# A change to a kernel

A Trainium2 kernel in raw Bass. Each change is traced through the code before it is run; then its result is given, and at the end why.

## The inputs

From the reference program:

~~~python
D_MODEL = 1024
BATCH = 1
SEQ = 1024
DEPTH = 2
CHUNK = 64
N_MEM = 256
N_HEADS = 4
HEAD_DIM = 64
BRANCH_W = N_HEADS * HEAD_DIM
N_BRANCH = 4
Q_BLOCK = 128
ROPE_BASE = 10000.0
N_EXPERTS = 16
N_GROUPS = 4
EXPERTS_PER_GROUP = N_EXPERTS // N_GROUPS
TOP_K = 2
D_EXPERT = 512
DEEPNORM_ALPHA = (2.0 * DEPTH) ** 0.25
DEEPNORM_BETA = (8.0 * DEPTH) ** -0.25
LN_EPS = 1e-5
GN_EPS = 1e-6
MASK_VALUE = -1e30
FOX_FORGET_BIAS = 2.0
COL_SIZES = (
    BRANCH_W, BRANCH_W, BRANCH_W, N_HEADS,
    BRANCH_W, BRANCH_W, BRANCH_W, BRANCH_W,
    BRANCH_W, BRANCH_W, BRANCH_W, BRANCH_W,
    BRANCH_W,
    N_BRANCH * D_MODEL,
)
SPLIT_POINTS = tuple(int(v) for v in np.cumsum(COL_SIZES)[:-1])
N_IN = int(sum(COL_SIZES))
FOX_F_COL = 3 * BRANCH_W
kernel_name = 'hybrid_fox_retnet_hgrn2_mem_moe_deepnorm'
_drawn_inputs = setup_inputs
def setup_inputs(seed: int = 0) -> dict:
    key = jax.random.key(seed)
    ks = jax.random.split(key, 16)
    nrm = jax.random.normal
    f32 = jnp.float32
    x = nrm(ks[0], (BATCH, SEQ, D_MODEL), f32)
    mem = nrm(ks[1], (BATCH, N_MEM, D_MODEL), f32)
    w_in = nrm(ks[2], (DEPTH, D_MODEL, N_IN), f32) * D_MODEL ** -0.5
    b_in = 0.02 * nrm(ks[3], (DEPTH, N_IN), f32)
    b_in = b_in.at[:, FOX_F_COL:FOX_F_COL + N_HEADS].add(FOX_FORGET_BIAS)
    w_mem_kv = nrm(ks[4], (DEPTH, D_MODEL, 2 * BRANCH_W), f32) * D_MODEL ** -0.5
    hgrn_lb = 1.0 + 0.1 * nrm(ks[5], (DEPTH, BRANCH_W), f32)
    hgrn_norm_g = 1.0 + 0.1 * nrm(ks[6], (DEPTH, HEAD_DIM), f32)
    w_branch = nrm(ks[7], (DEPTH, N_BRANCH, BRANCH_W, D_MODEL), f32) * (BRANCH_W ** -0.5) * DEEPNORM_BETA
    w_out = nrm(ks[8], (DEPTH, D_MODEL, D_MODEL), f32) * (D_MODEL ** -0.5) * DEEPNORM_BETA
    ln_g = 1.0 + 0.1 * nrm(ks[9], (DEPTH, 2, D_MODEL), f32)
    ln_b = 0.02 * nrm(ks[10], (DEPTH, 2, D_MODEL), f32)
    w_router = nrm(ks[11], (D_MODEL, N_EXPERTS), f32) * D_MODEL ** -0.5
    b_router = 0.01 * nrm(ks[12], (N_EXPERTS,), f32)
    w_e_in = nrm(ks[13], (DEPTH, N_EXPERTS, D_MODEL, 2 * D_EXPERT), f32) * D_MODEL ** -0.5
    w_e_out = nrm(ks[14], (DEPTH, N_EXPERTS, D_EXPERT, D_MODEL), f32) * (D_EXPERT ** -0.5) * DEEPNORM_BETA
    return {'x': x, 'mem': mem, 'w_in': w_in, 'b_in': b_in, 'w_mem_kv': w_mem_kv,
            'hgrn_lb': hgrn_lb, 'hgrn_norm_g': hgrn_norm_g, 'w_branch': w_branch, 'w_out': w_out,
            'ln_g': ln_g, 'ln_b': ln_b, 'w_router': w_router, 'b_router': b_router,
            'w_e_in': w_e_in, 'w_e_out': w_e_out}
def setup_inputs(seed=0):
    import zlib
    import numpy as np
    out = dict(_drawn_inputs(seed))
    spreads = {}
    factors = {'hgrn_lb': 3.127}
    for name, (base, spread) in spreads.items():
        noise = np.random.default_rng([zlib.crc32(name.encode()), seed]).standard_normal(out[name].shape)
        drawn = base * np.exp(spread * noise) if base else spread * noise
        out[name] = __import__('jax').numpy.asarray(drawn.astype(out[name].dtype))
    for name, factor in factors.items():
        out[name] = (out[name] * factor).astype(out[name].dtype)
    return out
~~~

## The kernel

This version passes the check below. Parts that the changes do not touch are left out, as marked.

~~~python
from contextlib import ExitStack
import concourse.bass as bass
from concourse import mybir
F32 = mybir.dt.float32
I32 = mybir.dt.int32
U32 = mybir.dt.uint32
F16 = mybir.dt.float16
BF16 = mybir.dt.bfloat16
ALU = mybir.AluOpType
ACT = mybir.ActivationFunctionType
AX = mybir.AxisListType
P = 128
LAYERS = 2
NEXT = LAYERS - 1
T = 1024
D = 1024
NT = T // P
KD = D // P
H = 4
HD = 64
BW = H * HD
# ... lines 22 to 25 left out
E = 16
NG = 4
EPG = E // NG
FE = 512
KF = FE // P
HALF = 512
ALPHA = (2.0 * LAYERS) ** 0.25
# ... lines 33 to 36 left out
SX = 2.0 ** 4
SW = 2.0 ** 10
UN = 1.0 / (SX * SW)
SPARE = 2
NAT = 5
WSTEP = 2.0 ** 12
C_FQ, C_FK, C_FV, C_FF = 0, BW, 2 * BW, 3 * BW
C_RQ = 3 * BW + H
C_HF = C_RQ + 4 * BW
C_MQ = C_HF + 4 * BW
# ... lines 47 to 53 stand in the diff
OUT_U = GATE_U + GATES
GW = 2 * P
GROUPS = 4 * GATES
PRE = 2
ORDER = (0, 1, 3, 2)
# ... lines 59 to 62 left out
ATT = H + 1
CONST = {}
_at = 0
# ... lines 66 to 72 stand in the diff
def trunk(nc, x, mem, w_in, b_in, w_mem_kv, hgrn_lb, hgrn_norm_g, w_branch, w_out, ln_g, ln_b,
          w_router, b_router, w_e_in, w_e_out, consts, chunk_mask, out):
    with ExitStack() as ctx:
# ... lines 76 to 79 left out
        per = {}
        def sem(name, per_layer=0):
            s = ctx.enter_context(nc.semaphore(name))
            per[name] = per_layer
            return s
# ... lines 85 to 92 stand in the diff
        RA = sb("RA", [P, 8 * T])
        RC = sb("RC", [P, 8 * T])
        W = [sb(f"W{i}", [P, 8 + SPARE, HALF]) for i in range(2)]
        WK = sb("WK", [P, 4096])
        BR = sb("BR", [P, N_NAT])
# ... lines 98 to 115 left out
        tab = sb("tab", [1, TAB_W], U32)
        tabf = sb("tabf", [P, TAB_W])
        PA, PB, PC, PD = pb("PA"), pb("PB"), pb("PC"), pb("PD")
        def co(name):
            a, b = CONST[name]
            return CO[:, a:b]
        ident = co("ident")
# ... lines 123 to 138 left out
        cb = [OT[:, i * T:(i + 1) * T] for i in (1, 2, 5, 6)]
        lnp = [BR[:, 0:D], BR[:, D:2 * D], RA[:, 5 * D:6 * D], RA[:, 7 * D:8 * D]]
        zeros = RA[:, 7 * D:8 * D]
        x2 = [OT[:, i * D:(i + 1) * D] for i in range(NT)]
# ... lines 143 to 160 stand in the diff
        def heads(ap, n=H):
            return ap.rearrange("p (h d) -> p h d", h=n)
        def by_bank(psum, n, c0=0):
            return psum[:, :, c0:c0 + 2 * n].rearrange("p a (j d) -> p j a d", j=2)
# ... lines 165 to 170 left out
        def over(ap, n):
            return ap.unsqueeze(2).to_broadcast([ap.shape[0], ap.shape[1], n])
        c_ld = sem("c_ld")
        x0_ld = sem("x0_ld")
        zero_ok = sem("zero_ok")
# ... lines 176 to 184 stand in the diff
        lb_v = sem("lb_v")
        lb_a = sem("lb_a")
        par_ld = sem("par_ld", 6 * 16)
# ... lines 188 to 280 left out
        row_ld = sem("row_ld")
        row_tr = sem("row_tr")
        row_hi = sem("row_hi")
        row_lo = sem("row_lo")
        wei_ld = [sem(f"wei_ld{k}") for k in range(KD)]
        wei_used = sem("wei_used")
        weo_ld = [sem(f"weo_ld{k}") for k in range(KF)]
# ... lines 288 to 294 stand in the diff
        ei_lo = sem("ei_lo")
        eo_hi = sem("eo_hi")
        eo_lo = sem("eo_lo")
        y_ev = sem("y_ev")
        y_st = sem("y_st")
        y_ld = [sem(f"y_ld{i}", 2 * 16) for i in range(4)]
        f_ms = sem("f_ms", NT)
        f_nrm = sem("f_nrm", NT)
# ... lines 303 to 308 stand in the diff
            if t < NT:
                return XS[:, part, :, t * P:(t + 1) * P]
            return memS[:, part, :, (t - NT) * P:(t - NT + 1) * P]
# ... lines 312 to 326 left out
        def loads(eng, i):
            at_ = TAB_C + 1 + i if isinstance(i, int) else i + (TAB_C + 1)
            return eng.value_load(tab[0:1, bass.ds(at_, 1)], min_val=0, max_val=LAYERS * E)
# ... lines 330 to 347 left out
        def _(sp):
            def load_unit(at, l, u):
# ... lines 350 to 354 left out
                if GATE_U <= u < OUT_U:
                    n, c0 = ORDER[(u - GATE_U) // 4], (u - GATE_U) % 4 * GW
# ... lines 357 to 365 left out
                if u == 0:
                    c0, n, src = 0, 2 * BW, w_mem_kv
                elif u in (1, 2, 3):
                    c0, n = {1: (C_FQ, 2 * BW), 2: (C_MQ, BW), 3: (C_FV, BW + H)}[u]
                    src = w_in
                elif u < GATE_U:
                    c0, n, src = C_RQ + (u - 4) * HALF, HALF, w_in
                else:
                    c0, n, src = (u - OUT_U) * HALF, HALF, w_out
# ... lines 375 to 378 left out
            first = lambda s, n: n
# ... lines 380 to 393 left out
            with sp.Fori(0, LAYERS) as l:
# ... lines 395 to 398 left out
                for i, src in enumerate((ln_g, ln_b)):
                    sp.dma_start(lnp[i], src[l, 0:1, :].to_broadcast([P, D])).then_inc(lnp_ld, 16)
                sp.wait_ge(x0_ld, 16)
                for i in range(4):
                    sp.wait_ge(x2_st[i], at(x2_st[i], 16))
                    sp.sem_inc(passed, 1)
                sp.wait_ge(mix_ok, at(mix_ok, 16))
                e0 = l * E
                for t in range(NT + 3):
# ... lines 408 to 410 left out
                    if t == 1:
                        for k in range(KD):
                            sp.wait_ge(ei_lo, e0 * KD + (k + 1))
                            sp.dma_start(WEI[:, k, :], w_e_in[l, 0, k * P:(k + 1) * P, :]).then_inc(wei_ld[k], 16)
                    if t == NT:
                        sp.wait_ge(o_mm, at(o_mm, NT))
                        for k in range(KF):
                            sp.wait_ge(eo_lo, e0 * KF + (k + 1))
                            sp.dma_start(WEO[:, k, :], w_e_out[l, 0, k * P:(k + 1) * P, :]).then_inc(weo_ld[k], 16)
                        for i, src in enumerate((ln_g, ln_b)):
                            sp.dma_start(lnp[2 + i], src[l, 1:2, :].to_broadcast([P, D])).then_inc(ln2_ld, 16)
                    if t >= 3:
# ... lines 423 to 463 stand in the diff
                        sp.wait_ge(f_ms, at(f_ms, t - 3))
                    sp.dma_start(x2[t], y_sum[t * P:(t + 1) * P, :]).then_inc(y_ld[t % 4], 16)
            for i in range(4):
                sp.wait_ge(x2_st[i], LAYERS * per[x2_st[i].name] + 16)
        @block.gpsimd
        def _(pool):
# ... lines 470 to 480 left out
            with pool.Fori(0, LAYERS) as l:
                at = lambda s, n: l * per[s.name] + n
                pool.wait_ge(par_ld, at(par_ld, 48))
                pool.sem_inc(passed, 1)
                pool.dma_start(BR[:, :], b_in[bass.ds(l, 1), C_FV:C_MQ].to_broadcast([P, N_NAT])).then_inc(par_ld, 16)
                pool.dma_start(ngain[:, :], hgrn_norm_g[bass.ds(l, 1), :].to_broadcast([P, HD])).then_inc(par_ld, 16)
                pool.dma_start(omlb[:, :], keep_rate[bass.ds(l, 1), :].to_broadcast([P, BW])).then_inc(par_ld, 16)
                for t in range(NT):
                    pool.wait_ge(h_var, at(h_var, t + 1))
                    nc.gpsimd.tensor_tensor(st[:, 8:12], st[:, 4:8], co("mhalf"), ALU.pow).then_inc(h_rstd, 1)
# ... lines 491 to 526 stand in the diff
                    add_rows(i - 1)
                add_rows(before_last)
                add_rows(last)
                with pool.If(l < LAYERS - 1):
                    bias_rows(NEXT)
                pool.wait_ge(f_x2, at(f_x2, NT))
                pool.sem_inc(passed, 1)
        @block.scalar
        def _(act):
# ... lines 536 to 551 left out
            def evict_qk(at, j):
                c, half = qk_part(j)
                act.wait_ge(pj, at(pj, j + 1))
                nc.scalar.activation(qkT[:, c, half * HALF:(half + 1) * HALF], PA[:, j % 2, :], ACT.Identity,
                                     bias=bT[:, c:c + 1], scale=UN).then_inc(pj_a, 1)
            def copy_kv(at, j):
                act.wait_ge(pj, at(pj, j + 1))
                nc.scalar.activation(MKV[:, j, :], PA[:, j % 2, 0:BW], ACT.Copy, scale=UN).then_inc(pj_a, 1)
            first = lambda s, n: n
            for i in range(MT + NT):
# ... lines 562 to 564 left out
                nc.scalar.activation(in_part(0, nat_tile(i)), flat(nat_bank(i)).rearrange("p (k q) -> p k q", k=8),
                                     ACT.Copy, scale=SX).then_inc(nat_a, 1)
# ... lines 567 to 572 left out
            nc.scalar.activation(WRS[:, 0, :, :], wr[:, :, :], ACT.Copy, scale=SW).then_inc(wr_hi, 1)
            act.wait_ge(lb_v, 1)
            nc.scalar.activation(WK[0:1, 3072:3072 + 2 * BW], WK[0:1, 2048:2048 + 2 * BW], ACT.Exp).then_inc(lb_a, 1)
            act.wait_ge(nat_v, NT + MT)
            act.dma_start(mem_t, RA[:, 0:KD * N_MEM].bitcast(F16)).then_inc(mt_st, 16)
# ... lines 578 to 585 stand in the diff
            with act.Fori(0, LAYERS) as l:
                at = lambda s, n: l * per[s.name] + n
                for j in range(8, 16):
# ... lines 589 to 697 left out
                def gate_tanh(g):
                    u, place, n, d, c, half = gate(g)
# ... lines 700 to 740 left out
                e0 = l * E
                for t in range(NT + 1):
                    if t < NT:
# ... lines 744 to 747 left out
                        act.wait_ge(wei_ld[t], (e0 + 1) * 16)
                        nc.scalar.activation(EIS[:, 0, t, :], WEI[:, t, :], ACT.Copy, scale=SW).then_inc(ei_hi, 1)
                    if t >= 1:
                        act.wait_ge(x1_tr, at(x1_tr, t))
                        nc.scalar.activation(X1S[:, 0, :, :], flat(PC).rearrange("p (k q) -> p k q", k=KD), ACT.Copy,
                                             scale=SX).then_inc(x1_hi, 1)
                act.wait_ge(rt_v, at(rt_v, 1))
                nc.scalar.activation(m12[:, 1, :], m12[:, 1, :], ACT.Exp).then_inc(rt_a, 1)
                for k in range(KF):
                    act.wait_ge(weo_ld[k], (e0 + 1) * 16)
                    nc.scalar.activation(EOS[:, 0, k, :], WEO[:, k, :], ACT.Copy, scale=SW).then_inc(eo_hi, 1)
                act.wait_ge(tab_ok, at(tab_ok, 1))
                act.sem_inc(passed, 1)
                before_last = act.value_load(tab[0:1, TILES + 2:TILES + 3], min_val=E - 2, max_val=TILES - 3)
                last = before_last + 1
                g0 = act.value_load(tab[0:1, TILES + 1:TILES + 2], min_val=0, max_val=TILES)
                def ei_high(i, before):
                    for k in range(KD):
                        act.wait_ge(wei_ld[k], (before + 1) * 16)
                        act.wait_ge(wei_used, (g0 + i) * KD + (k + 1))
                        nc.scalar.activation(EIS[:, 0, k, :], WEI[:, k, :], ACT.Copy, scale=SW).then_inc(ei_hi, 1)
                def eo_high(i, before):
                    for k in range(KF):
                        act.wait_ge(weo_ld[k], (before + 1) * 16)
                        act.wait_ge(weo_used, (g0 + i) * KF + (k + 1))
# ... lines 773 to 790 stand in the diff
                        ei_high(i + 1, c1)
                    store_rows(i - 1)
                    hidden_high(i)
                    with act.If(c0 < c1):
# ... lines 795 to 799 left out
                row_high(1)
                with act.If(loads(act, 0) < loads(act, 1)):
                    ei_high(1, e0 + 1)
# ... lines 803 to 809 stand in the diff
                    ei_high(2, c1)
                store_rows(0, False)
                hidden_high(1)
                with act.If(c0 < c1):
# ... lines 814 to 820 left out
                c0, c1 = loads(act, before_last), loads(act, last)
# ... lines 822 to 867 left out
        def _(v):
            tt, ts, stt = nc.vector.tensor_tensor, nc.vector.tensor_scalar, nc.vector.scalar_tensor_tensor
# ... lines 870 to 876 left out
            def low_part(dst, src, scale, high):
                return stt(dst, src, scale, high, ALU.mult, ALU.subtract)
# ... lines 879 to 885 left out
            first = lambda s, n: n
# ... lines 887 to 914 left out
            with v.Fori(0, LAYERS) as l:
# ... lines 916 to 964 left out
                def softmax_max_mem(t):
# ... lines 966 to 972 left out
                    ts(nm[:, b, 4:8], nm[:, b, 0:4], -QK_SCALE, None, ALU.mult).then_inc(mx_ok, 1)
# ... lines 974 to 976 left out
                def normalize(g):
                    v.wait_ge(rs_cp, at(rs_cp, g + 1))
                    v.wait_ge(pv_mm, at(pv_mm, g // 2 * 3 + g % 2 + 3))
                    tt(ON[:, 0, :], PD[:, 0, 0:BW], RSB[g % 2], ALU.mult).then_inc(o_ev, 1)
                def att_low(t, branch):
                    v.wait_ge(ot_hi, at(ot_hi, 2 * t + (branch == 3) + 1))
                    hi, lo = (OTS[:, i, 2 * branch:2 * branch + 2, t * P:(t + 1) * P] for i in range(2))
                    low_part(lo, ON[:, 0, :].rearrange("p (j q) -> p j q", j=2), SX, hi).then_inc(ot_cp, 1)
                    v.drain()
                def evict_half(x):
                    u, t, j = half_of(x)
                    if u >= 6:
# ... lines 989 to 995 stand in the diff
                    cs = co("cos")[:, t * 32:(t + 1) * 32].unsqueeze(1).to_broadcast([P, 16, 32])
                    tt(A4.rearrange("p (h d) -> p h d", h=16),
                       RN[:, t, 0:HALF].rearrange("p (h d) -> p h d", h=16), cs, ALU.mult)
# ... lines 999 to 1005 left out
                    tt(heads(KDC[t % 2]), heads(ROT[:, BW:2 * BW]), over(co("kdec"), HD), ALU.mult).then_inc(r_rot, 1)
# ... lines 1007 to 1161 left out
                e0 = l * E
# ... lines 1163 to 1195 left out
                def t3(ap, n=NT):
                    return ap.rearrange("p (t e) -> p t e", t=n)
                pr, s1, s2, both, idx = (te(i) for i in range(5))
                both = both[:, 0:NT * E // 2].bitcast(BF16)
                small = WK[:, 3072:4096]
                m8, mi, gm = small[:, 0:NT], small[:, 16:16 + NT], small[:, 32:32 + NT * NG]
# ... lines 1202 to 1232 left out
                cnt, ntl, cum, base = (small[:, 128 + 16 * i:144 + 16 * i] for i in range(4))
# ... lines 1234 to 1237 left out
                nc.vector.tensor_reduce(ntl, t3(idx, E), AX.X, ALU.add)
                v.drain()
                nc.vector.tensor_tensor_scan(cum, co("ones")[:, 0:E], ntl, 0.0, ALU.mult, ALU.add)
# ... lines 1241 to 1247 stand in the diff
                for j, s in enumerate((s1, s2)):
                    tt(s, s, off, ALU.mult)
                    v.drain()
                    nc.vector.tensor_reduce(gm[:, j * NT:(j + 1) * NT], t3(s), AX.X, ALU.add)
                    v.drain()
                tile_i, tile_f, rank_f, who = (small[:, 768 + 16 * i:784 + 16 * i] for i in range(4))
# ... lines 1254 to 1266 stand in the diff
                tt(who.rearrange("p (j t) -> p j t", j=2), co("tokid").unsqueeze(1).to_broadcast([P, 2, NT]),
                   rank_f.rearrange("p (j t) -> p j t", j=2), ALU.subtract)
# ... lines 1269 to 1292 stand in the diff
                ts(tabf[:, TAB_C + 1:TAB_W], tabf[:, TAB_C + 1:TAB_W], tabf[:, TAB_C:TAB_C + 1], None, ALU.add)
                v.drain()
                nc.vector.tensor_copy(tab[:, :], tabf[0:1, :])
# ... lines 1296 to 1317 left out
                v.sem_inc(inv_a, 1)
                before_last = v.value_load(tab[0:1, TILES + 2:TILES + 3], min_val=E - 2, max_val=TILES - 3)
                last = before_last + 1
                g0 = v.value_load(tab[0:1, TILES + 1:TILES + 2], min_val=0, max_val=TILES)
                def ei_low(before):
                    for k in range(KD):
                        v.wait_ge(ei_hi, before * KD + (k + 1))
                        low_part(EIS[:, 1, k, :], WEI[:, k, :], SW, EIS[:, 0, k, :]).then_inc(ei_lo, 1)
                def eo_low(before):
                    for k in range(KF):
                        v.wait_ge(eo_hi, before * KF + (k + 1))
# ... lines 1329 to 1350 stand in the diff
                with v.If(loads(v, 0) < loads(v, 1)):
                    ei_low(l * E + 1)
                hidden_low(0)
                hidden(1)
                row_low(2)
                with v.Fori(1, last) as i:
                    c0, c1, c2 = loads(v, i - 1), loads(v, i), loads(v, i + 1)
# ... lines 1358 to 1365 left out
                c0, c1 = loads(v, before_last), loads(v, last)
# ... lines 1367 to 1395 left out
        def _(pe):
            mm = nc.tensor.matmul
            def transposes(dst, src, n):
                for k in range(n):
                    q = nc.tensor.transpose(flat(dst)[:, k * P:(k + 1) * P], src[:, k * P:(k + 1) * P], ident)
                return q
# ... lines 1402 to 1433 left out
            def project_qk(at, u, j):
                c, half = qk_part(j)
# ... lines 1436 to 1457 left out
            with pe.Fori(0, LAYERS) as l:
# ... lines 1459 to 1691 left out
                for t in range(NT):
# ... lines 1693 to 1705 left out
                    for c in range(2):
                        rc = slice(c * CH, (c + 1) * CH)
                        for h in range(H):
                            rows, p = head(0, h)
# ... lines 1710 to 1717 left out
                    for h in range(H):
                        rows, p = head(0, h)
# ... lines 1720 to 1724 left out
                    for h in range(H):
                        rows, p = head(0, h)
                        o = PD[:, h % 2, P + p * HD:P + (p + 1) * HD]
                        mm(o, AT[:, h * P:(h + 1) * P], val[:, h * HD:(h + 1) * HD], start=h < 2, stop=False,
                           skip_group_check=True)
                    for c in range(2):
                        for h in range(H):
                            rows, p = head(0, h)
# ... lines 1733 to 1753 left out
                for t in range(NT + 2):
# ... lines 1755 to 1772 left out
                    if 1 <= t <= NT:
                        pe.wait_ge(o_x1, at(o_x1, t))
                        transposes(PC, X1[:, t - 1, :], 8).then_inc(x1_tr, 1)
# ... lines 1776 to 1778 left out
                for back in range(1, NT + 1):
                    q = mm(PD[:, 1, back * E:(NT + 1) * E], co("ones_b").bitcast(BF16), both[:, 0:(NT + 1 - back) * E],
                           start=False, stop=back == NT, skip_group_check=True)
                q.then_inc(rank_mm, 1)
                pe.wait_ge(inv_a, at(inv_a, 1))
                pe.sem_inc(passed, 1)
# ... lines 1785 to 1815 stand in the diff
                    for k in range(KF):
# ... lines 1817 to 1843 stand in the diff
                    pe.sem_inc(passed, 1)
                    for j in range(4):
                        memory_kv(later, j)
                    pe.wait_ge(y_ev, g0 + last + 2)
                    bias_turn(later)
                    for t in range(NT):
# ... lines 1850 to 1852 left out
                        transposes([PC, PD][t % 2], x2[t], 8).then_inc(x2_tr, 1)
# ... lines 1854 to 1859 left out
                    pe.sem_inc(passed, 1)
def constants():
    import numpy as np
    c = np.zeros((P, N_CONST), np.float32)
    def put(name, value):
        a, b = CONST[name]
        c[:, a:b] = np.asarray(value, np.float64).reshape(P, b - a)
# ... lines 1867 to 1887 left out
    cum = same & (j_ <= i_)
    put("c_cum", cum)
    put("c_mid", cum * 1.0 - (same & (j_ % CH < CH // 2)))
    put("c_rest", same & (j_ > i_))
    put("c_end", np.stack([i < CH, i >= CH], 1))
# ... lines 1893 to 1902 stand in the diff
def kernel(**inputs):
    import numpy as _np
    import concourse.bacc as _bacc
# ... lines 1906 to 1917 left out
~~~

## The check

Each version is built for the chip and then run in the instruction-level simulator with its race detector on. The run must end, and the outputs must be finite and agree with the reference within bounds. A version can fail by a data race, a semaphore race, a deadlock, NaN or inf, wrong values, a read of memory that it has not written, or a refusal by the build. The simulator fills memory that was never written with NaN and refuses most reads of bytes that still belong to an earlier tile.

## Change 1, to the kernel above

~~~diff
--- before.py
+++ after.py
@@ -47,7 +47,12 @@
 C_GATE = C_MQ + BW
 N_IN = C_GATE + NBR * D
 N_NAT = C_MQ - C_FV
-TILES = 2 * T // P + E
+RM = P
+RR = 32
+R = RM + RR
+RQ = P // RR
+DQ = D // RQ
+TILES = 30
 TAB_N, TAB_G, TAB_B, TAB_C = TILES, TILES + 1, TILES + 2, TILES + 3
 TAB_W = TAB_C + 1 + TILES
 GATE_U, GATES = 8, NBR * 4
@@ -66,7 +71,7 @@
 for _name, _width in (("ident", 128), ("ident_b", 64), ("causal_b", 64), ("rmask", 512), ("qdec", 256), ("kdec", 4), ("gtile", 2),
                       ("cos", 256), ("sin", 512), ("c_mid", 128), ("c_cum", 128), ("c_rest", 128), ("c_end", 2),
                       ("before_b", 64), ("ones_b", 64), ("ones", 16), ("thr", 8), ("iota128", 128), ("tokid", NT),
-                      ("mhalf", 4)):
+                      ("mhalf", 4), ("slot_m", 1), ("slot_r", 1)):
     CONST[_name] = (_at, _at + _width)
     _at += _width
 N_CONST = _at
@@ -85,8 +90,8 @@
         def dram(name, shape, dt=F32):
             return nc.dram_tensor(name, shape, dt, kind="Internal").ap()
         mem_t = dram("mem_t", [P, 2 * KD * N_MEM], F16)
-        x1_rows = dram("x1_rows", [T + P, D])
-        y_sum = dram("y_sum", [T + P, D])
+        x1_rows = dram("x1_rows", [T + R, D])
+        y_sum = dram("y_sum", [T + R, D])
         keep_rate = dram("keep_rate", [LAYERS, BW])
         XT = sb("XT", [P, KD * T])
         OT = sb("OT", [P, 8 * T])
@@ -143,18 +148,22 @@
         xres = [MKV[:, :, :].rearrange("p a c -> p (a c)"), WK[:, 3 * D:4 * D]]
         WEI = OT[:, :].rearrange("p (c t) -> p c t", c=8)
         WEO = RA[:, 0:4 * T].rearrange("p (k n) -> p k n", k=KF)
-        ROW = RA[:, 4 * T:5 * T]
-        ROWS = RA[:, 6 * T:7 * T].bitcast(F16).rearrange("p (s n) -> p s n", s=2)
+        ROW, ROW_R = RC[:, 0:T], RC[:, T:T + DQ]
+        ROWS = RC[:, 2 * T:2 * T + KD * R].bitcast(F16).rearrange("p (s k q) -> p s k q", s=2, k=KD)
         EIS = XT[:, :].bitcast(F16).rearrange("p (s k n) -> p s k n", s=2, k=KD)
         EOS = W[1][:, 0:8, :].rearrange("p k n -> p (k n)").bitcast(F16).rearrange("p (s k n) -> p s k n", s=2, k=KF)
-        YROW = WK[:, 2048:3072]
-        src_row = BR[:, NT * P:NT * P + TILES].bitcast(U32)
-        row_wt = BR[:, NT * P + TILES:NT * P + 2 * TILES]
-        at_row = BR[:, NT * P + 2 * TILES:NT * P + 2 * TILES + 2].bitcast(U32)
-        PICK = BR[:, 0:NT * P].bitcast(F16).rearrange("p (a s) -> p a s", a=2 * NT)
+        YROW, YROW_R = WK[:, 2 * T:3 * T], WK[:, 3 * T:3 * T + DQ]
+        src_row = BR[:, NT * P:NT * P + 2 * TILES].bitcast(U32).rearrange("p (i a) -> p i a", a=2)
+        row_wt = BR[:, NT * P + 2 * TILES:NT * P + 4 * TILES].rearrange("p (a i) -> p a i", a=2)
+        at_row = BR[:, NT * P + 4 * TILES:NT * P + 4 * TILES + 4].bitcast(U32)
+        PICK = BR[:, 0:NT * 4 * TILES].bitcast(F16).rearrange("p (a s) -> p a s", a=2 * NT)
         PLACE = WK[:, T:2 * T].bitcast(F16).rearrange("p (a r) -> p a r", a=2 * NT)
+        PLACE_R = WK[:, 2 * T:2 * T + NT * RR].bitcast(F16).rearrange("p (a r) -> p a r", a=2 * NT)
         X1S = WK[:, 2 * T:3 * T].bitcast(F16).rearrange("p (s k q) -> p s k q", s=2, k=KD)
-        HIDS = WK[:, 1024:1536].bitcast(F16).rearrange("p (s n) -> p s n", s=2)
+        SIL, HID = WK[:, 0:KF * R], WK[:, KF * R:2 * KF * R]
+        HIDS = WK[:, 2 * KF * R:3 * KF * R].bitcast(F16).rearrange("p (s k q) -> p s k q", s=2, k=KF)
+        x1_quarters = x1_rows.rearrange("t (j d) -> (t j) d", j=RQ)
+        y_quarters = y_sum.rearrange("t (j d) -> (t j) d", j=RQ)
         b_rows = WK[0:6 + NBR * KD, 7 * HALF:7 * HALF + P]
         def flat(psum, n=2 * HALF):
             return psum[:, :, :].rearrange("p a b -> p (a b)")[:, 0:n]
@@ -176,9 +185,9 @@
         zero_st = sem("zero_st")
         x1_st = sem("x1_st", NT * 16)
         y_init = sem("y_init", NT * 16)
-        inv_a = sem("inv_a", 2)
-        inv_mm = sem("inv_mm", 2)
-        inv_ok = sem("inv_ok", 2)
+        inv_a = sem("inv_a", 3)
+        inv_mm = sem("inv_mm", 3)
+        inv_ok = sem("inv_ok", 3)
         at_src = sem("at_src")
         at_dst = sem("at_dst")
         lb_ld = sem("lb_ld")
@@ -288,7 +297,6 @@
         weo_used = sem("weo_used")
         hid_sil = sem("hid_sil")
         hid_ok = sem("hid_ok")
-        hid_tr = sem("hid_tr")
         hid_hi = sem("hid_hi")
         hid_lo = sem("hid_lo")
         ei_hi = sem("ei_hi")
@@ -303,6 +311,13 @@
         f_x2 = sem("f_x2", NT)
         x2_st = [sem(f"x2_st{i}", 2 * 16) for i in range(4)]
         passed = sem("passed")
+        XR, YR = PB[:, 1, 0:2 * P], PB[:, 1, 2 * P:2 * P + DQ]
+        def hid_gate(k):
+            return PA[:, k // 2, k % 2 * R:(k % 2 + 1) * R]
+        def hid_up(k):
+            return PA[:, k, 2 * R:3 * R] if k < 2 else PB[:, 0, (k - 2) * R:(k - 1) * R]
+        def rest_rows(part):
+            return ROWS[:, part, :, RM:R].rearrange("p (j b) r -> p b j r", b=2)
         def turned(branch):
             return PC[:, 1, BW:2 * BW] if branch == 2 else PD[:, 1, 0:BW]
         def in_part(part, t):
@@ -423,41 +438,27 @@
                         sp.wait_ge(o_x1, at(o_x1, t - 2))
                         sp.dma_start(x1_rows[(t - 3) * P:(t - 2) * P, :], X1[:, t - 3, :]).then_inc(x1_st, 16)
                         sp.dma_start(y_sum[(t - 3) * P:(t - 2) * P, :], X1[:, t - 3, :]).then_inc(y_init, 16)
+                with sp.Fori(1, E) as e:
+                    for k in range(KD):
+                        sp.wait_ge(ei_lo, (e + e0) * KD + (k + 1))
+                        sp.dma_start(WEI[:, k, :], w_e_in[l, e, k * P:(k + 1) * P, :]).then_inc(wei_ld[k], 16)
+                    for k in range(KF):
+                        sp.wait_ge(eo_lo, (e + e0) * KF + (k + 1))
+                        sp.dma_start(WEO[:, k, :], w_e_out[l, e, k * P:(k + 1) * P, :]).then_inc(weo_ld[k], 16)
                 sp.wait_ge(tab_ok, at(tab_ok, 1))
                 sp.sem_inc(passed, 1)
                 before_last = sp.value_load(tab[0:1, TILES + 2:TILES + 3], min_val=E - 2, max_val=TILES - 3)
                 last = before_last + 1
                 g0 = sp.value_load(tab[0:1, TILES + 1:TILES + 2], min_val=0, max_val=TILES)
-                def load_ei(i, before):
-                    e = sp.value_load(tab[0:1, bass.ds(i, 1)], min_val=0, max_val=E - 1)
-                    for k in range(KD):
-                        sp.wait_ge(ei_lo, before * KD + (k + 1))
-                        sp.dma_start(WEI[:, k, :], w_e_in[l, e, k * P:(k + 1) * P, :]).then_inc(wei_ld[k], 16)
-                def load_eo(i, before):
-                    e = sp.value_load(tab[0:1, bass.ds(i, 1)], min_val=0, max_val=E - 1)
-                    for k in range(KF):
-                        sp.wait_ge(eo_lo, before * KF + (k + 1))
-                        sp.dma_start(WEO[:, k, :], w_e_out[l, e, k * P:(k + 1) * P, :]).then_inc(weo_ld[k], 16)
-                with sp.If(loads(sp, 0) < loads(sp, 1)):
-                    load_ei(1, e0 + 1)
-                with sp.Fori(1, last) as i:
-                    c0, c1, c2 = loads(sp, i - 1), loads(sp, i), loads(sp, i + 1)
-                    with sp.If(c1 < c2):
-                        load_ei(i + 1, c1)
-                    with sp.If(c0 < c1):
-                        load_eo(i, c0)
-                c0, c1 = loads(sp, before_last), loads(sp, last)
-                with sp.If(c0 < c1):
-                    load_eo(last, c0)
                 with sp.If(l < LAYERS - 1):
                     later = lambda s, n: NEXT * per[s.name] + n
                     load_unit(later, NEXT, 0)
                     sp.wait_ge(mt_st, 16)
-                    sp.wait_ge(eo_lo, loads(sp, last) * KF + KF)
+                    sp.wait_ge(eo_lo, (E + 1) * KF)
                     sp.dma_start(RA[:, 0:KD * N_MEM].bitcast(F16), mem_t).then_inc(mt_ld, 16)
                     sp.wait_ge(weo_used, (g0 + last + 2) * KF)
                     load_unit(later, NEXT, 1)
-                sp.wait_ge(y_st, (g0 + last + 1) * 16)
+                sp.wait_ge(y_st, (g0 + last + 1) * 32)
                 sp.sem_inc(passed, 1)
                 for t in range(NT):
                     if t >= 4:
@@ -491,36 +492,47 @@
                 def gather(column):
                     nc.gpsimd.indirect_dma_start(ROW, None, x1_rows, bass.IndirectOffsetOnAxis(column, 0)
                                                  ).then_inc(row_ld, 16)
+                def gather_rest(column):
+                    nc.gpsimd.indirect_dma_start(ROW_R, None, x1_quarters, bass.IndirectOffsetOnAxis(column, 0)
+                                                 ).then_inc(row_ld, 16)
                 def gather_tile(i):
                     pool.wait_ge(row_tr, g0 + i + l)
-                    nc.gpsimd.tensor_copy(at_row[:, 0:1], src_row[:, bass.ds(i, 1)]).then_inc(at_src, 1)
+                    nc.gpsimd.tensor_copy(at_row[:, 0:2].unsqueeze(1), src_row[:, bass.ds(i, 1), :]).then_inc(at_src, 1)
                     pool.wait_ge(at_src, g0 + i + (l + 1))
                     pool.sem_inc(passed, 1)
                     gather(at_row[:, 0:1])
+                    gather_rest(at_row[:, 1:2])
                 def add_rows(i):
                     pool.wait_ge(y_ev, g0 + i + 2)
-                    nc.gpsimd.tensor_copy(at_row[:, 1:2], src_row[:, bass.ds(i, 1)]).then_inc(at_dst, 1)
+                    nc.gpsimd.tensor_copy(at_row[:, 2:4].unsqueeze(1), src_row[:, bass.ds(i, 1), :]).then_inc(at_dst, 1)
                     pool.wait_ge(at_dst, g0 + i + 1)
                     pool.sem_inc(passed, 1)
-                    nc.gpsimd.indirect_dma_start(y_sum, bass.IndirectOffsetOnAxis(at_row[:, 1:2], 0), YROW, None,
+                    nc.gpsimd.indirect_dma_start(y_sum, bass.IndirectOffsetOnAxis(at_row[:, 2:3], 0), YROW, None,
+                                                 compute_op=ALU.add).then_inc(y_st, 16)
+                    nc.gpsimd.indirect_dma_start(y_quarters, bass.IndirectOffsetOnAxis(at_row[:, 3:4], 0), YROW_R, None,
                                                  compute_op=ALU.add).then_inc(y_st, 16)
                 pool.wait_ge(x1_st, at(x1_st, NT * 16))
-                pool.wait_ge(zero_st, 32)
+                pool.wait_ge(y_init, at(y_init, NT * 16))
+                pool.wait_ge(zero_st, 64)
                 pool.wait_ge(inv_ok, at(inv_ok, 1))
                 pool.sem_inc(passed, 1)
-                gather(src_row[:, 0:1])
+                gather(src_row[:, 0, 0:1])
+                pool.wait_ge(inv_ok, at(inv_ok, 2))
+                pool.sem_inc(passed, 1)
+                gather_rest(src_row[:, 0, 1:2])
                 pool.wait_ge(tab_ok, at(tab_ok, 1))
-                pool.wait_ge(y_init, at(y_init, NT * 16))
                 pool.sem_inc(passed, 1)
                 before_last = pool.value_load(tab[0:1, TILES + 2:TILES + 3], min_val=E - 2, max_val=TILES - 3)
                 last = before_last + 1
                 g0 = pool.value_load(tab[0:1, TILES + 1:TILES + 2], min_val=0, max_val=TILES)
                 pool.wait_ge(row_tr, g0 + (l + 1))
                 pool.sem_inc(passed, 1)
-                gather(src_row[:, 1:2])
+                gather(src_row[:, 1, 0:1])
+                gather_rest(src_row[:, 1, 1:2])
                 pool.wait_ge(row_tr, g0 + (l + 2))
                 pool.sem_inc(passed, 1)
-                gather(src_row[:, 2:3])
+                gather(src_row[:, 2, 0:1])
+                gather_rest(src_row[:, 2, 1:2])
                 pool.sem_inc(at_src, 3)
                 with pool.Fori(1, last) as i:
                     gather_tile(i + 2)
@@ -578,8 +590,9 @@
             act.wait_ge(par_ld, 48)
             act.dma_start(out[0], x[0]).then_inc(x0_ld, 16)
             act.wait_ge(zero_ok, 1)
-            act.dma_start(x1_rows[T:T + P, :], zeros).then_inc(zero_st, 16)
-            act.dma_start(y_sum[T:T + P, :], zeros).then_inc(zero_st, 16)
+            for rows in (x1_rows, y_sum):
+                act.dma_start(rows[T:T + P, :], zeros).then_inc(zero_st, 16)
+                act.dma_start(rows[T + P:T + R, :], zeros[0:RR, :]).then_inc(zero_st, 16)
             bias_columns(first)
             for j in range(4, 8):
                 evict_qk(first, j)
@@ -773,18 +786,23 @@
                         nc.scalar.activation(EOS[:, 0, k, :], WEO[:, k, :], ACT.Copy, scale=SW).then_inc(eo_hi, 1)
                 def row_high(i):
                     act.wait_ge(row_tr, g0 + i + (l + 1))
-                    nc.scalar.activation(ROWS[:, 0, :], flat(PC), ACT.Copy, scale=SX).then_inc(row_hi, 1)
+                    nc.scalar.activation(rest_rows(0), XR.rearrange("p (b j r) -> p b j r", b=2, j=RQ), ACT.Copy, scale=SX)
+                    nc.scalar.activation(ROWS[:, 0, :, 0:RM], flat(PC).rearrange("p (k q) -> p k q", k=KD), ACT.Copy,
+                                         scale=SX).then_inc(row_hi, 1)
                 def hidden_high(i):
-                    act.wait_ge(hid_tr, g0 + i + 1)
-                    nc.scalar.activation(HIDS[:, 0, :], PD[:, 0, :], ACT.Copy, scale=SX).then_inc(hid_hi, 1)
+                    act.wait_ge(hid_ok, g0 + i + 1)
+                    nc.scalar.activation(HIDS[:, 0, :, :], HID.rearrange("p (k q) -> p k q", k=KF), ACT.Copy, scale=SX
+                                         ).then_inc(hid_hi, 1)
                 def silu(i):
                     act.wait_ge(wei_used, (g0 + i + 2) * KD)
-                    nc.scalar.activation(WK[:, 0:FE], PA[:, 0, :], ACT.Silu, scale=UN).then_inc(hid_sil, 1)
+                    nc.scalar.activation(SIL.rearrange("p (j n) -> p j n", j=2), PA[:, :, 0:2 * R], ACT.Silu, scale=UN
+                                         ).then_inc(hid_sil, 1)
                 def store_rows(i, after=True):
                     act.wait_ge(weo_used, (g0 + i + 2) * KF)
                     if after:
-                        act.wait_ge(y_st, (g0 + i) * 16)
-                    nc.scalar.activation(YROW, flat(PB), ACT.Copy, scale=row_wt[:, bass.ds(i, 1)]).then_inc(y_ev, 1)
+                        act.wait_ge(y_st, (g0 + i) * 32)
+                    nc.scalar.activation(YROW, flat(PD), ACT.Copy, scale=row_wt[:, 0, bass.ds(i, 1)])
+                    nc.scalar.activation(YROW_R, YR, ACT.Copy, scale=row_wt[:, 1, bass.ds(i, 1)]).then_inc(y_ev, 1)
                 def act_step(i):
                     c0, c1, c2 = loads(act, i - 1), loads(act, i), loads(act, i + 1)
                     with act.If(c1 < c2):
@@ -803,7 +821,7 @@
                 hidden_high(0)
                 silu(1)
                 row_high(2)
-                act.wait_ge(inv_ok, at(inv_ok, 2))
+                act.wait_ge(inv_ok, at(inv_ok, 3))
                 act.sem_inc(passed, 1)
                 c0, c1, c2 = loads(act, 0), loads(act, 1), loads(act, 2)
                 with act.If(c1 < c2):
@@ -989,7 +1007,7 @@
                         evict_proj(j, HN[:, t, u % 2 * HALF:(u % 2 + 1) * HALF], C_HF + u % 2 * HALF)
                         return
                     if u == 4 and t == NT - 1:
-                        v.wait_ge(zero_st, 32)
+                        v.wait_ge(zero_st, 64)
                     evict_proj(j, RN[:, t, u % 2 * HALF:(u % 2 + 1) * HALF], C_RQ + u % 2 * HALF)
                 def rotate(t):
                     X8 = RN[:, t, 0:HALF].rearrange("p (h d) -> p h d", h=8)
@@ -1241,7 +1259,7 @@
                 v.drain()
                 tt(base, cum, ntl, ALU.subtract)
                 v.drain()
-                ts(base, base, float(P), None, ALU.mult)
+                ts(base, base, float(R), None, ALU.mult)
                 v.drain()
                 tt(t3(off), t3(rank), base.unsqueeze(1).to_broadcast([P, NT, E]), ALU.add)
                 v.drain()
@@ -1254,13 +1272,13 @@
                 rest = small[:, 832:848]
                 wpart = small[:, 848:872].bitcast(F16).rearrange("p (i a) -> p i a", i=3)
                 weight = m12[:, 2:4, :].rearrange("p j t -> p (j t)")
-                nc.vector.tensor_copy(tile_i.bitcast(I32), gm[:, 0:2 * NT])
-                v.drain()
-                ts(tile_i.bitcast(I32), tile_i.bitcast(I32), 7, None, ALU.arith_shift_right)
+                ts(tile_i.bitcast(I32), gm[:, 0:2 * NT], 0.5, 1024.0 / R, ALU.add, ALU.mult)
+                v.drain()
+                ts(tile_i.bitcast(I32), tile_i.bitcast(I32), 10, None, ALU.arith_shift_right)
                 v.drain()
                 nc.vector.tensor_copy(tile_f, tile_i.bitcast(I32))
                 v.drain()
-                stt(rank_f, tile_f, -float(P), gm[:, 0:2 * NT], ALU.mult, ALU.add)
+                stt(rank_f, tile_f, -float(R), gm[:, 0:2 * NT], ALU.mult, ALU.add)
                 tt(PICK[:, :, 3 * TILES:4 * TILES], over(tile_f, TILES),
                    co("iota128")[:, 0:TILES].unsqueeze(1).to_broadcast([P, 2 * NT, TILES]), ALU.is_equal)
                 v.drain()
@@ -1269,24 +1287,22 @@
                 tt(PLACE, over(rank_f, P), co("iota128").unsqueeze(1).to_broadcast([P, 2 * NT, P]), ALU.is_equal)
                 v.drain()
                 tt(PICK[:, :, 0:TILES], PICK[:, :, 3 * TILES:4 * TILES], over(who, TILES), ALU.mult).then_inc(inv_a, 1)
+                ts(rank_f, rank_f, -float(RM), None, ALU.add)
+                v.drain()
+                tt(PLACE_R, over(rank_f, RR), co("iota128")[:, 0:RR].unsqueeze(1).to_broadcast([P, 2 * NT, RR]), ALU.is_equal
+                   ).then_inc(inv_a, 1)
                 exq = small[:, 256:256 + TILES * E]
                 tt(tabf[:, TILES + 1:TILES + 2], tabf[:, TILES + 1:TILES + 2], tabf[:, TILES:TILES + 1], ALU.add)
-                has, begin = (small[:, 192 + 16 * i:208 + 16 * i] for i in range(2))
+                begin = small[:, 192:208]
                 tt(begin, cum, ntl, ALU.subtract)
-                ts(has, ntl, 0.0, None, ALU.is_gt)
                 nc.vector.tensor_copy(tabf[:, TAB_C:TAB_C + 1], tabf[:, TAB_W - 1:TAB_W])
-                tt(t3(exq, TILES), cum.unsqueeze(1).to_broadcast([P, TILES, E]), over(co("iota128")[:, 0:TILES], E), ALU.is_le)
                 v.wait_ge(inv_mm, at(inv_mm, 1))
-                ts(src_row[:, :], PC[:, 0, 0:TILES], co("tokid")[:, 0:1], 2.0 * T, ALU.add, ALU.add).then_inc(inv_ok, 1)
-                v.drain()
-                nc.vector.tensor_reduce(tabf[:, 0:TILES], t3(exq, TILES), AX.X, ALU.add)
+                ts(src_row[:, :, 0], PC[:, 0, 0:TILES], co("slot_m"), None, ALU.add).then_inc(inv_ok, 1)
                 nc.vector.tensor_copy(tabf[:, TILES:TILES + 1], cum[:, E - 1:E])
                 ts(tabf[:, TILES + 2:TILES + 3], cum[:, E - 1:E], -2.0, None, ALU.add)
-                v.drain()
-                ts(tabf[:, 0:TILES], tabf[:, 0:TILES], float(E - 1), None, ALU.min)
                 tt(t3(exq, TILES), begin.unsqueeze(1).to_broadcast([P, TILES, E]), over(co("iota128")[:, 0:TILES], E), ALU.is_le)
-                v.drain()
-                tt(t3(exq, TILES), t3(exq, TILES), has.unsqueeze(1).to_broadcast([P, TILES, E]), ALU.mult)
+                v.wait_ge(inv_mm, at(inv_mm, 2))
+                ts(src_row[:, :, 1], PC[:, 1, 0:TILES], float(RQ), co("slot_r"), ALU.mult, ALU.add).then_inc(inv_ok, 1)
                 v.drain()
                 nc.vector.tensor_reduce(tabf[:, TAB_C + 1:TAB_W], t3(exq, TILES), AX.X, ALU.add)
                 v.drain()
@@ -1329,22 +1345,27 @@
                         low_part(EOS[:, 1, k, :], WEO[:, k, :], SW, EOS[:, 0, k, :]).then_inc(eo_lo, 1)
                 def row_low(i):
                     v.wait_ge(row_hi, g0 + i + (l + 1))
-                    low_part(ROWS[:, 1, :], flat(PC), SX, ROWS[:, 0, :]).then_inc(row_lo, 1)
+                    low_part(rest_rows(1), XR.rearrange("p (b j r) -> p b j r", b=2, j=RQ), SX, rest_rows(0))
+                    low_part(ROWS[:, 1, :, 0:RM], flat(PC).rearrange("p (k q) -> p k q", k=KD), SX, ROWS[:, 0, :, 0:RM]
+                             ).then_inc(row_lo, 1)
                 def hidden_low(i):
                     v.wait_ge(hid_hi, g0 + i + 1)
-                    low_part(HIDS[:, 1, :], PD[:, 0, :], SX, HIDS[:, 0, :]).then_inc(hid_lo, 1)
+                    low_part(HIDS[:, 1, :, :], HID.rearrange("p (k q) -> p k q", k=KF), SX, HIDS[:, 0, :, :]).then_inc(hid_lo, 1)
                 def hidden(i):
                     v.wait_ge(hid_sil, g0 + i + 1)
-                    stt(WK[:, 512:1024], PA[:, 1, :], UN, WK[:, 0:512], ALU.mult, ALU.mult).then_inc(hid_ok, 1)
+                    stt(HID[:, 0:2 * R].rearrange("p (j n) -> p j n", j=2), PA[:, :, 2 * R:3 * R], UN,
+                        SIL[:, 0:2 * R].rearrange("p (j n) -> p j n", j=2), ALU.mult, ALU.mult)
+                    stt(HID[:, 2 * R:4 * R], PB[:, 0, 0:2 * R], UN, SIL[:, 2 * R:4 * R], ALU.mult, ALU.mult).then_inc(hid_ok, 1)
                 row_low(0)
-                v.wait_ge(inv_mm, at(inv_mm, 2))
-                ts(row_wt[:, :], PD[:, 1, 2 * TILES:3 * TILES], 1.0 / WSTEP, None, ALU.mult)
-                v.drain()
-                tt(row_wt[:, :], row_wt[:, :], PD[:, 1, TILES:2 * TILES], ALU.add)
-                v.drain()
-                stt(row_wt[:, :], row_wt[:, :], 1.0 / WSTEP, PD[:, 1, 0:TILES], ALU.mult, ALU.add)
-                v.drain()
-                ts(row_wt[:, :], row_wt[:, :], UN / ALPHA, None, ALU.mult).then_inc(inv_ok, 1)
+                v.wait_ge(inv_mm, at(inv_mm, 3))
+                parts = [PD[:, :, i * TILES:(i + 1) * TILES] for i in range(3)]
+                ts(row_wt, parts[2], 1.0 / WSTEP, None, ALU.mult)
+                v.drain()
+                tt(row_wt, row_wt, parts[1], ALU.add)
+                v.drain()
+                stt(row_wt, row_wt, 1.0 / WSTEP, parts[0], ALU.mult, ALU.add)
+                v.drain()
+                ts(row_wt, row_wt, UN / ALPHA, None, ALU.mult).then_inc(inv_ok, 1)
                 eo_low(e0)
                 hidden(0)
                 row_low(1)
@@ -1785,31 +1806,39 @@
                 for i in range(2 * NT):
                     q = mm(PC[:, 0, 0:TILES], PLACE[:, i, :], PICK[:, i, 0:TILES], start=i == 0, stop=i == 2 * NT - 1)
                 q.then_inc(inv_mm, 1)
+                pe.wait_ge(inv_a, at(inv_a, 2))
+                for i in range(2 * NT):
+                    for j in range(RQ):
+                        q = mm(PC[j * RR:(j + 1) * RR, 1, 0:TILES], PLACE_R[:, i, :], PICK[:, i, 0:TILES], start=i == 0,
+                               stop=i == 2 * NT - 1)
+                q.then_inc(inv_mm, 1)
                 pe.wait_ge(tab_ok, at(tab_ok, 1))
                 pe.sem_inc(passed, 1)
                 before_last = pe.value_load(tab[0:1, TILES + 2:TILES + 3], min_val=E - 2, max_val=TILES - 3)
                 last = before_last + 1
                 g0 = pe.value_load(tab[0:1, TILES + 1:TILES + 2], min_val=0, max_val=TILES)
-                def transpose_rows(i, first=False):
-                    pe.wait_ge(row_ld, (g0 + i) * 16 + (l + 1) * 16)
-                    if not first:
+                def transpose_rows(i, lead=False):
+                    pe.wait_ge(row_ld, (g0 + i) * 32 + (l + 1) * 32)
+                    if not lead:
                         pe.wait_ge(row_lo, g0 + i + l)
-                    transposes(PC, ROW, 8).then_inc(row_tr, 1)
-                def first_product(i, c):
+                    transposes(PC, ROW, 8)
+                    for b in range(2):
+                        q = nc.tensor.transpose(XR[:, b * P:(b + 1) * P], ROW_R[:, b * P:(b + 1) * P], ident)
+                    q.then_inc(row_tr, 1)
+                def first_product(i, c, lead=False):
                     pe.wait_ge(row_lo, g0 + i + (l + 1))
+                    if not lead:
+                        pe.wait_ge(hid_ok, g0 + i)
                     for k in range(KD):
                         pe.wait_ge(ei_lo, c * KD + (k + 1))
-                        for a, b in ((0, 0), (0, 1), (1, 0)):
-                            for half in range(2):
-                                q = mm(PA[:, half, :], ROWS[:, a, k * P:(k + 1) * P],
-                                       EIS[:, b, k, half * HALF:(half + 1) * HALF],
-                                       start=k == 0 and a + b == 0, stop=k == KD - 1 and a == 1)
+                        for b, dst in enumerate((hid_gate(0), hid_gate(2), hid_up(2), hid_gate(1), hid_gate(3), hid_up(3),
+                                                 hid_up(0), hid_up(1))):
+                            n = (0, 2, KF + 2, 1, 3, KF + 3, KF, KF + 1)[b]
+                            for s, x in ((0, 0), (0, 1), (1, 0)):
+                                q = mm(dst, EIS[:, s, k, n * P:(n + 1) * P], ROWS[:, x, k, :],
+                                       start=k == 0 and b < 3 and s + x == 0, stop=k == KD - 1 and s == 1,
+                                       skip_group_check=True)
                         q.then_inc(wei_used, 1)
-                def transpose_hidden(i):
-                    pe.wait_ge(hid_ok, g0 + i + 1)
-                    for k in range(KF):
-                        q = nc.tensor.transpose(PD[:, 0, k * P:(k + 1) * P], WK[:, 512 + k * P:512 + (k + 1) * P], ident)
-                    q.then_inc(hid_tr, 1)
                 def second_product(i, c):
                     pe.wait_ge(hid_lo, g0 + i + 1)
                     pe.wait_ge(y_ev, g0 + i + 1)
@@ -1817,27 +1846,39 @@
                         pe.wait_ge(eo_lo, c * KF + (k + 1))
                         for a, b in ((0, 0), (0, 1), (1, 0)):
                             for half in range(2):
-                                q = mm(PB[:, half, :], HIDS[:, a, k * P:(k + 1) * P],
-                                       EOS[:, b, k, half * HALF:(half + 1) * HALF],
+                                mm(PD[:, half, :], HIDS[:, a, k, 0:RM], EOS[:, b, k, half * HALF:(half + 1) * HALF],
+                                   start=k == 0 and a + b == 0, stop=k == KF - 1 and a == 1)
+                def rest_product(i, ahead):
+                    if ahead:
+                        pe.wait_ge(row_lo, g0 + i + (l + 3))
+                    for k in range(KF):
+                        for a, b in ((0, 0), (0, 1), (1, 0)):
+                            for j in range(RQ):
+                                q = mm(YR[j * RR:(j + 1) * RR, :], HIDS[:, a, k, RM:R], EOS[:, b, k, j * DQ:(j + 1) * DQ],
                                        start=k == 0 and a + b == 0, stop=k == KF - 1 and a == 1)
                         q.then_inc(weo_used, 1)
-                pe.wait_ge(inv_ok, at(inv_ok, 1))
+                pe.wait_ge(inv_ok, at(inv_ok, 2))
                 transpose_rows(0, True)
-                pe.wait_ge(inv_a, at(inv_a, 2))
+                pe.wait_ge(inv_a, at(inv_a, 3))
                 for i in range(2 * NT):
-                    q = mm(PD[:, 1, 0:3 * TILES], PLACE[:, i, :], PICK[:, i, TILES:4 * TILES], start=i == 0,
+                    q = mm(PD[:, 0, 0:3 * TILES], PLACE[:, i, :], PICK[:, i, TILES:4 * TILES], start=i == 0,
                            stop=i == 2 * NT - 1)
+                for i in range(2 * NT):
+                    for j in range(RQ):
+                        q = mm(PD[j * RR:(j + 1) * RR, 1, 0:3 * TILES], PLACE_R[:, i, :], PICK[:, i, TILES:4 * TILES],
+                               start=i == 0, stop=i == 2 * NT - 1)
                 q.then_inc(inv_mm, 1)
-                first_product(0, loads(pe, 0))
+                first_product(0, loads(pe, 0), True)
                 transpose_rows(1)
-                transpose_hidden(0)
                 with pe.Fori(0, last) as i:
                     c1, c2 = loads(pe, i), loads(pe, i + 1)
                     first_product(i + 1, c2)
+                    pe.wait_ge(y_ev, g0 + i + 1)
                     transpose_rows(i + 2)
                     second_product(i, c1)
-                    transpose_hidden(i + 1)
+                    rest_product(i, True)
                 second_product(last, loads(pe, last))
+                rest_product(last, False)
                 with pe.If(l < LAYERS - 1):
                     later = lambda s, n: NEXT * per[s.name] + n
                     pe.wait_ge(mt_ld, at(mt_ld, 16))
@@ -1893,10 +1934,12 @@
     put_bf16("before_b", j_ < i_)
     put_bf16("ones_b", np.ones((P, P)))
     put("ones", np.ones((P, 16)))
-    put("thr", np.tile(np.where(np.arange(8) == 0, -1, np.arange(8) * P), (P, 1)))
+    put("thr", np.tile(np.where(np.arange(8) == 0, -1, np.arange(8) * R), (P, 1)))
     put("iota128", np.tile(i, (P, 1)))
     put("tokid", i[:, None] + P * np.arange(NT)[None, :] - T)
     put("mhalf", np.full((P, 4), -0.5))
+    put("slot_m", T + i)
+    put("slot_r", RQ * (T + RM + i % RR) + i // RR)
     return c, (same & (j_ <= i_)).astype(np.int32)
 _INS = ['x', 'mem', 'w_in', 'b_in', 'w_mem_kv', 'hgrn_lb', 'hgrn_norm_g', 'w_branch', 'w_out', 'ln_g', 'ln_b',
         'w_router', 'b_router', 'w_e_in', 'w_e_out']
~~~

### Trace

1. The diff in order.
- Tiles become R = 160 slots (RM = 128 plus RR = 32), and TILES goes 32 to 30.
- Constants `slot_m` and `slot_r` are added; DRAM rows become T+160.
- ROW, ROW_R and ROWS move to RC. YROW_R, PLACE_R, SIL, HID and HIDS are laid out in WK; src_row, row_wt, at_row and PICK in BR.
- inv_* go to 3 per layer; hid_tr is removed.
- XR and YR share PB bank 1. Gates sit in PA, ups in PA and PB bank 0.
- SP loads every expert in a plain `Fori(1, E)`.
- Pool issues two gathers and two adds per tile.
- zero_st goes to 64.
- ACT and DVE row, hidden and store helpers are rewritten.
- DVE table and inverse code changes: base, tile_i, PLACE_R, and the expert table is dropped.
- PE swaps the first product's operands and adds `rest_product`.
- thr is scaled by R.

2. Tile count. `thr` starts at -1, so an expert with no tokens still gets one tile. The total is at most 16 + floor(2048/160) = 28. The dummy tile is index 28, under 30. An expert has at most 1024 tokens, 7 tiles; thr 0 to 1120 has 8 entries. Every expert is loaded, so dropping `has` leaves the load counts unchanged.

3. Slot arithmetic. `(n+0.5)*6.4` then `>> 10`: n=159 gives 1020.8, tile 0; n=160 gives 1027.2, tile 1. Either rounding is harmless. who = token - T - rank, at least -1183, is exact in fp16. Main: plus T+r gives token. Rest: 4*(token-T-128-r) + 4*(T+128+r) + j = 4*token + j, the right quarter row. Empty slots hit rows T to T+159, zeroed by four DMAs, 64 increments. `rank_f` is shifted only after PLACE and who have read it, with a drain between.

4. Layouts.
- PICK: 960 words = 1920 fp16 = 16*120.
- src_row 1024:1084, row_wt 1084:1144, at_row 1144:1148.
- PLACE_R: 256 words = 16*32 fp16.
- ROWS: 1280 words = 2*8*160 fp16.
- SIL 0:640, HID 640:1280, HIDS 1280:1920.
- HID and HIDS overlap PLACE (1024:2048). Its last readers, the PD matmuls, precede `first_product(0)` on PE, and hidden(0) follows wei_used through silu. The Trainium skill's TensorE page says matmuls start and complete in program order.
- PLACE_R lies on X1S, whose matmuls precede rank_mm. YROW_R lies on small[0:256], finished before `store_rows(0)`.

5. Does anything else still live in RC at the first gather? The definition of X1 is left out; pool now waits x1_st and also y_init before that gather, and inv_ok follows the X1 transposes. Any X1 reader printed is therefore done.

6. Table. tabf[:, 0:30] is no longer written in the loop, yet `tensor_copy(tab[:, :], tabf[0:1, :])` copies it. Does it hold NaN? On layer 0, columns TILES and TAB_W-1 are also read before their loop writes, so an initial fill exists in left-out lines; its extent is not printed. No engine loads entries 0 to 29 any more. This stays a small residue.

7. SP loop. Expert 1 waits `(1+e0)*KD + k+1`, equal to the old `load_ei(1, e0+1)`. The order changes from ei(e+1), eo(e) to eo(e), ei(e+1). Does it block? eo(e) waits for the low part of eo(e-1), finished in the step where e-1 began; ACT asks for ei(e+1) no earlier than e's first tile. No cycle. The final `(E+1)*KF` equals the old loads(last)*KF+KF with loads(last)=16.

8. Gather counts. row_ld gains 32 per tile; PE waits (g0+i)*32+(l+1)*32, all outstanding increments, and the next gather waits row_tr. y_st: store_rows(i) waits (g0+i)*32, every earlier add. at_row columns 0:2 and 2:4 are rewritten only after the DMAs that read them have finished.

9. First product. Starts fall on gate0 (PA0), gate2 (PA1), up2 (PB0), once per bank; the others find clear bits and overwrite, as the Trainium skill's PSUM page allows for disjoint columns. Column blocks (0,2,6,1,3,7,4,5) match the gate and up places. SIL's j halves give gates 0,1 and 2,3, HID likewise. PA reuse: `first_product(i)` waits hid_ok g0+i.

10. Is the bank shared by XR and YR safe? Trip 0: PE does first(1), waits y_ev g0+1, transposes tile 2, second(0), then rest(0) waits row_lo g0+l+3, that is row_low(2). ACT reaches row_high(2) before store_rows(0), DVE reaches row_low(2) after hidden(1); neither needs rest(0). Middle trip i: the y_ev wait means store(i-1) has read YR before XR is transposed; the row_lo wait means ACT and DVE have read XR before YR is written. ACT's read of YR follows weo_used of that product, so it cannot meet DVE's XR read. Last: second(last) waits y_ev; row_lo(last+1) was consumed in trip last-1. The tail of act_step is left out; the pattern needs row_high(i+2) in it.

11. HIDS reuse: hidden_high(i) follows store_rows(i-1), which waits weo_used for tile i-1, now raised in `rest_product` after both products. HID reuse: hidden(i+1) follows hidden_low(i), which waited hid_hi.

12. Rest mapping: XR column b*128+j*32+r holds feature 256j+128b+d, k=2j+b, matching rest_rows. YR quadrant j receives EOS columns j*256 on, so its quarter is right. Four groups in one bank use separate quadrants, which the PSUM page calls independent. The inverse's PC bank 1 matmuls run beside a DVE read of bank 0 only; transpose_rows(0) waits inv_ok 2.

13. Weights: PD[:, :, i*30:(i+1)*30] is [P,2,30], the same as row_wt; one PSUM input each. second_product(0) overwrites PD after hid_lo, later on DVE than row_wt.

14. The two adds of a tile are in flight together on y_sum. Do they touch the same bytes? One expert's slots hold distinct tokens, and empty slots T+p and T+128+r are distinct, so no byte is shared. A detector that ignores indices could object, but no printed line shows that.

15. Forecast: no fault follows from the printed lines. The riskiest access is XR against YR in PB bank 1, closed by `pe.wait_ge(y_ev, g0 + i + 1)` and the row_lo wait in `rest_product`. Residues are the tabf fill and the paired adds. A pass is expected.

Verdict before the run: it passes the check (chance of passing: 75 in 100).

### Result

The version was refused by the build.

~~~text
AssertionError: scalar_tensor_tensor: in1 lowers to [[16384, 128], [160, 2], [320, 4], [1, 32]], which has 3 free dimensions of more than one element; the compiler back end takes at most two besides the partition dimension (contiguous dimensions merge: slice or rearrange the operand so that they do, or issue one scalar_tensor_tensor per outer index) (the compiler back end: "ScalarTensorTensor instruction requires 2D or 3D inputs")
  line 885, in trunk: @block.vector
  line 1359, in _: row_low(0)
  line 1348, in row_low: low_part(rest_rows(1), XR.rearrange("p (b j r) -> p b j r", b=2, j=RQ), SX, rest_rows(0))
  line 896, in low_part: return stt(dst, src, scale, high, ALU.mult, ALU.subtract)
~~~

## Trying a fix

The build refuses the first `low_part` in `row_low`, called by `row_low(0)`. Its `in1` is `rest_rows(0)`. `ROWS[:, part, :, RM:R]` has k step R = 160, and k = 2j+b splits into b (step 160, count 2), j (step 320, count 4) and r (step 1, count 32). None of these merge, so there are three free dimensions where `scalar_tensor_tensor` takes two. The changed `low_part(rest_rows(1), ...)` line set it off. Putting k in its natural order would only move the third dimension to `XR`, stored as b, j, r. One instruction per b leaves j and r on the `ROWS` operands and one contiguous 128-column run of `XR`. The other printed `low_part` and `stt` calls of the change need at most two free dimensions.

~~~diff
--- before.py
+++ after.py
@@ -1346,5 +1346,7 @@
                 def row_low(i):
                     v.wait_ge(row_hi, g0 + i + (l + 1))
-                    low_part(rest_rows(1), XR.rearrange("p (b j r) -> p b j r", b=2, j=RQ), SX, rest_rows(0))
+                    for b in range(2):
+                        low_part(rest_rows(1)[:, b, :, :], XR[:, b * P:(b + 1) * P].rearrange("p (j r) -> p j r", j=RQ), SX,
+                                 rest_rows(0)[:, b, :, :])
                     low_part(ROWS[:, 1, :, 0:RM], flat(PC).rearrange("p (k q) -> p k q", k=KD), SX, ROWS[:, 0, :, 0:RM]
                              ).then_inc(row_lo, 1)
~~~

Each of the two instructions has `ROWS` operands of steps 320 and 1, so the refused shape is gone. Together they cover the same 256 columns; the increment of `row_lo` stays on the main-row instruction after both, so no count or space changes. The scalar block was traced before the refusal and passed. The tensor block comes later and is untried, as are the `tabf` fill and the two adds in flight together; these keep the forecast moderate. Chance of passing: 77 in 100.

The patched version failed with a data race.

~~~text
RaceCondition: Single-core race (core 0)
WRITE(tabf) without proper synchronization with prior op READ(tabf) which is DVE instruction #926, but this WRITE is only synchronized with DVE instructions through #924.
Prior Instruction I-6451 : DVE TensorTensor out=[dt.float32@tabf_set+31:[[64, 128], [1, 1]]] in=[dt.float32@tabf_set+31:[[64, 128], [1, 1]], dt.float32@tabf_set+30:[[64, 128], [1, 1]]] op=AluOpType.add 
Current Instruction I-6460 : DVE TensorCopy out=[dt.float32@tabf_set+30:[[64, 128], [1, 1]]] in=[dt.float32@WK_set+3247:[[4096, 128], [1, 1]]] 
~~~

### A second try, on top of the first

The run shows the first fault gone; another that it hid now shows. I-6451 adds `tabf` columns 31 and 30, TILES+1 and TILES. I-6460 then copies `cum[:, E - 1:E]` (WK 3247) into column 30, and its ordering reaches only DVE #924, short of reader #926. The change removed the `v.drain()` after the first `src_row` write, which stood between them; `wait_ge(inv_mm, ...)` for 1 covers only DVE work up to an `inv_a` increment. `begin`, read by the later `is_le`, lost its drain too. Restoring it there covers both. The same slip stands in `hidden`: `hidden(1)` rewrites `HID`, which `hidden_low(0)` reads just before, while `hid_sil` comes from `first_product(1)`, which waits for no `hid_lo`. A drain opening `hidden` orders every such pair.

~~~diff
--- before.py
+++ after.py
@@ -1299,4 +1299,5 @@
                 v.wait_ge(inv_mm, at(inv_mm, 1))
                 ts(src_row[:, :, 0], PC[:, 0, 0:TILES], co("slot_m"), None, ALU.add).then_inc(inv_ok, 1)
+                v.drain()
                 nc.vector.tensor_copy(tabf[:, TILES:TILES + 1], cum[:, E - 1:E])
                 ts(tabf[:, TILES + 2:TILES + 3], cum[:, E - 1:E], -2.0, None, ALU.add)
@@ -1355,4 +1356,5 @@
                     low_part(HIDS[:, 1, :, :], HID.rearrange("p (k q) -> p k q", k=KF), SX, HIDS[:, 0, :, :]).then_inc(hid_lo, 1)
                 def hidden(i):
+                    v.drain()
                     v.wait_ge(hid_sil, g0 + i + 1)
                     stt(HID[:, 0:2 * R].rearrange("p (j n) -> p j n", j=2), PA[:, :, 2 * R:3 * R], UN,
~~~

The first drain finishes the readers of `tabf` column 30 and the write of `begin` before the copy and the compare. The second finishes `hidden_low` before `HID` is rewritten. Neither drain waits on another engine, so no count changes and no cycle can form. The run stopped inside the table code, so the whole expert loop is still unproved: the two adds in flight together and the left-out tail of `act_step` are the main remaining risks. Chance of passing: 76 in 100.

The patched version passed the check.

The run confirms that the split over b satisfies the build and that the patched version passes the check; it was not run on a chip. The patch cures the fault for the check and keeps the change's layout, paying one more low-part instruction per row tile. The drain after the first `src_row` write answers the reported race. The drain in `hidden` was not tested alone, so its need is argued from the printed lines, not proven.

## Why change 1 failed

The rule that decides the case is in the build's message: `scalar_tensor_tensor` takes at most two free dimensions once contiguous ones merge. Before the change the call used `ROWS[:, 0, :]` with `flat(PC)`, one contiguous run each, so the limit was never near.

The second fault has its own rule. The race detector counts a read followed by an overwrite on the Vector engine as unordered until a drain, or a wait whose chain covers the reader, stands between them. The printed code before the change had that drain ahead of the copy of `cum` into column TILES.

On a chip. The build refuses this version, so no program exists and nothing reaches a chip.

The trace in hindsight. Step 12 went wrong by omission. Its first sentence ends with "matching rest_rows", which settles where the values land but not whether the operand is legal. Nowhere was `low_part(rest_rows(1), ...)` lowered to steps and counts, and step 13 compared the weight operands' shapes and counted their PSUM inputs without counting any operand's dimensions against a limit. The printed code was enough to obtain the shape; the limit itself had to be known as a build rule.

Step 6 missed the second fault. It asked whether `tabf` held NaN and did not notice that the change removed both `v.drain()` calls between `tt(begin, cum, ntl, ALU.subtract)` and the comparison that reads `begin`. The first of them also stood between the add that reads column TILES and the copy that overwrites it, and the run refused that pair.

Step 11 let `hidden(i+1)` overwrite HID behind the read in `hidden_low(i)` on queue order alone. Step 15 then held that no fault follows from the printed lines, yet the refused operand shape and the removed drains are both printed. The arithmetic of steps 2 to 4 recounts correctly. The fill of `tabf` and the paired adds, left open in steps 6 and 14, did not stop the patched version.

To carry over. When a change slices or rearranges an operand of `scalar_tensor_tensor` differently, write each operand's steps and counts, merge what is contiguous, and count what is left: the build takes at most two free dimensions. When it removes a `v.drain()`, list each pair of Vector accesses to the same bytes that the drain stood between, overwrites after reads included, and look for another drain or a covering wait that still orders the pair.
